# A change to a kernel

A Trainium2 kernel in raw Bass. Each change is traced through the code before it is run; then its result is given, and at the end why.

## The inputs

From the reference program:

~~~python
D_MODEL = 1024
BATCH = 1
SEQ = 256
DEPTH = 1
HEAD_DIM = 64
RWKV_HEADS = 12
RWKV_WIDTH = RWKV_HEADS * HEAD_DIM
DECAY_LORA = 64
ICLR_LORA = 64
GATE_LORA = 128
ATTN_GROUPS = ((128, 1), (512, 4), (2048, 16))
HEADS_PER_GROUP = 4
ATTN_HEADS = HEADS_PER_GROUP * len(ATTN_GROUPS)
ATTN_WIDTH = ATTN_HEADS * HEAD_DIM
ATTN_OUT_WIDTH = HEADS_PER_GROUP * HEAD_DIM
ATTN_BLOCK = 128
ROPE_THETA = 10000.0
D_FF = -(-8 * D_MODEL // (3 * 256)) * 256
SHIFT_WIDTH = 3 * RWKV_WIDTH + DECAY_LORA + ICLR_LORA + GATE_LORA
IN_WIDTH = SHIFT_WIDTH + 3 * ATTN_WIDTH + 2 * D_MODEL
NORM_EPS = 1e-6
GN_EPS = 64e-5
DEPTH_2 = 2
HEAD_DIM_2 = D_MODEL // 16
NSA_HEADS = 8
NSA_KV_GROUPS = 2
FOX_HEADS = 4
MOBA_HEADS = 4
MIX_WIDTH = (NSA_HEADS + FOX_HEADS + MOBA_HEADS) * HEAD_DIM_2
ROPE_DIM = HEAD_DIM_2 // 4
ROPE_THETA_2 = 500000.0
CMP_LEN = 32
CMP_STRIDE = 16
CMP_HIDDEN = 4 * HEAD_DIM_2
SLC_LEN = 64
SLC_TOPN = 8
WIN = 512
MOBA_BLOCK = 256
MOBA_TOPK = 3
QBLOCK = 128
def setup_inputs(seed=0):
    out = dict(first_inputs(seed))
    for name, value in second_inputs(seed + 1).items():
        if name != "x":
            out[name + "_2"] = value
    return out
def setup_inputs(seed=0):
    import zlib
    import numpy as np
    out = dict(_drawn_inputs(seed))
    spreads = {}
    factors = {'g_post_mix': 3.297,
     'w2': 8.0,
     'k_k': 3.583,
     'k_a': 2.856,
     'lnx_w': 4.956,
     'lnx_b': 8.0,
     'g_pre_ffn': 2.757,
     'g_post_ffn': 4.017,
     'norm_g_2': 3.259,
     'b_ada_2': 5.547,
     'fox_fbias_2': 64.0,
     'cmp_pos_2': 6.478}
    for name, (base, spread) in spreads.items():
        noise = np.random.default_rng([zlib.crc32(name.encode()), seed]).standard_normal(out[name].shape)
        drawn = base * np.exp(spread * noise) if base else spread * noise
        out[name] = __import__('jax').numpy.asarray(drawn.astype(out[name].dtype))
    for name, factor in factors.items():
        out[name] = (out[name] * factor).astype(out[name].dtype)
    return out
~~~

## The kernel

This version passes the check below. Parts that the changes do not touch are left out, as marked.

~~~python
import math
from contextlib import ExitStack
import numpy as np
import concourse.bass as bass
from concourse import mybir
F32 = mybir.dt.float32
F32R = mybir.dt.float32r
I32 = mybir.dt.int32
ACT = mybir.ActivationFunctionType
ALU = mybir.AluOpType
AX = mybir.AxisListType
P = 128
D = 1024
S = 256
NT = S // P
KD = D // P
FF = 2816
FC = FF // 256
# ... lines 19 to 27 left out
SLOT = 4096
# ... lines 29 to 44 left out
def columns(widths):
    at, out = 0, {}
    for name, w in widths:
        out[name] = (at, w)
        at += w
    return out, at
# ... lines 51 to 54 left out
IN2_WIDTHS = (512, 512, 512, 512, 512, 284)
# ... lines 56 to 112 left out
def k_tiles(w):
    kdim, n = w.shape
    return np.ascontiguousarray(np.asarray(w).reshape(kdim // P, P, n).transpose(1, 0, 2).reshape(P, -1))
def chunked(w, width=512):
    return np.stack([k_tiles(w[:, j:j + width]) for j in range(0, w.shape[1], width)])
def by_tile(w):
    return np.stack([np.concatenate([k_tiles(w[:, j + n * P:j + (n + 1) * P]) for n in range(4)], 1) for j in range(0, w.shape[1], 512)])
# ... lines 120 to 122 left out
def layout(inp):
# ... lines 124 to 140 left out
    first = np.concatenate([shift, q, k, v[:, :512]], 1)
    in2 = []
    for l in range(LAYERS):
        w = g["w_in_2"][l]
        nq = w[:, :512].reshape(D, 2, 4, HD).transpose(0, 2, 1, 3).reshape(D, 512)
        part = lambda a, b: w[:, a:b]
        chunks = [
            np.concatenate([part(512, 640), part(640, 768), part(768, 896), part(1024, 1152)], 1),
            nq,
            part(1304, 1816),
            part(2076, 2588),
# ... lines 152 to 158 stand in the diff
    down = [g["w_ffn_out"][0]] + [g["ffn_w2_2"][l, f] for l in range(LAYERS) for f in range(2)]
    up = [w.reshape(D, 2, FC, 256).transpose(2, 0, 1, 3).reshape(FC, KD, P, 512).transpose(0, 2, 1, 3).reshape(FC, P, SLOT) for w in up]
    down = [w.reshape(FC, 2, P, D).transpose(0, 2, 1, 3).reshape(FC, P, 2 * D) for w in down]
# ... lines 162 to 183 left out
G_LAYER = G_FFN1 + FC
MIX2_CHUNKS = 7
IN2_ORDER = (0, 4, 5, 1, 2, 3)
PER_LAYER = 2 * FC + MIX2_CHUNKS
class Steps:
    def __init__(self, engine, sem):
        self.engine, self.sem, self.base, self.n = engine, sem, 0, 0
# ... lines 191 to 193 left out
    def settle(self):
        self.engine.wait_ge(self.sem, self.base + self.n)
def wait(engine, sem, value):
    if isinstance(value, int) and value <= 0:
        return
    engine.wait_ge(sem, value)
def build(nc, T, out):
    with ExitStack() as ctx:
# ... lines 202 to 209 left out
        hT = sb("hT", [P, KD, S])
        ring = sb("ring", [P, 2, SLOT])
        ring_down = sb("ring_down", [P, 2, 2 * D])
        with nc.sbuf_tensor("scratch_split", [P, 3072], F32R) as scratch_split:
# ... lines 214 to 218 left out
        with nc.sbuf_tensor("row_split", [P, D], F32R) as row_split:
# ... lines 220 to 233 left out
        mx, nb, rs, ri = (sb(n, [P, 24]) for n in ("mx", "neg_max", "row_sum", "row_scale"))
        c2_row = sb("c2_row", [P, D])
        sums = sb("ada_sums", [P, 2, 4])
        ARENA = 24064
        with nc.sbuf_tensor("split", [P, 18432], F32R) as split:
            pass
        arena = sb("arena", [P, ARENA])
        h_hi, h_lo = (split[:, a:a + 2048].rearrange("p (k n) -> p k n", k=KD) for a in (0, 2048))
# ... lines 242 to 245 left out
        bank = [psum[:, b, :] for b in range(8)]
        early = side = ring_down[:].rearrange("p b n -> p (b n)")
        lora = early[:, 0:2 * RW]
        def K(name, a=0, b=None):
            if name in EARLY_AT:
                at, w = EARLY_AT[name]
                return early[:, at + a:at + (w if b is None else b)]
            at, w = CONST_AT[name]
            return const[:, at + a:at + (w if b is None else b)]
# ... lines 255 to 260 left out
        def places(start, *widths):
            out = []
            for w in widths:
                out.append(arena[:, start:start + w])
                start += w
            assert start <= ARENA, start
            return out
# ... lines 268 to 288 left out
        xn_flat = xn[:].rearrange("p t n -> p (t n)")
        kk = xn_flat[:, 0:1536]
# ... lines 291 to 304 left out
        h1_hi, h1_lo = (split[:, a:a + 2048].rearrange("p (k n) -> p k n", k=KD) for a in (5120, 7168))
        piece = [(scratch_split[:, 0:1024], scratch_split[:, 1024:2048]), (scratch_split[:, 2048:3072], row_split[:]), (split[:, 9216:10240], split[:, 16384:17408])]
        gate_raw = [row[:, j * S:(j + 1) * S] for j in range(4)] + [cos2[:], sin2[:], raw_all[:, 512:512 + S], scratch[:, 2568:2568 + S]]
        ada_slot = arena[:, 19712:23808].rearrange("p (b n) -> p b n", b=4)
# ... lines 309 to 318 stand in the diff
        gh = gh.rearrange("p (h n) -> p h n", h=2)
# ... lines 320 to 326 stand in the diff
        ident = K("ident")
        s_params, s_const, s_x, s_lora, s_layers, s_c = (sem(n + "_loaded") for n in ("params", "const", "x", "lora", "layers", "c"))
        slot_full = [sem("slot0_full"), sem("slot1_full")]
        down_full = [sem("down0_full"), sem("down1_full")]
        ada_used = sem("ada_used")
        w_high, w_low, piece_used = sem("w_high"), sem("w_low"), sem("piece_used")
# ... lines 333 to 346 left out
        cm_full = sem("cm_full")
        cm_evac = sem("cm_evac")
# ... lines 349 to 352 left out
        tm_full = sem("tm_full")
# ... lines 354 to 361 left out
        ht_act = sem("ht_act")
        ht_dve = sem("ht_dve")
        ht_plain = sem("ht_plain")
        row_full = sem("row_full")
        row_ready = sem("row_ready")
# ... lines 367 to 466 left out
        def full_count(g, more=0):
            return 16 * (g // 2 + 1) + 8 * more
# ... lines 469 to 480 left out
        T2, Q2, R2 = tiles(["rope2", "copy", "rope2", "rope2"] + ["rope2"] * 4 + ["copy"] * 4 + ["rope2"] * 4,
# ... lines 482 to 487 stand in the diff
        def since(base, k):
            return base + max(k, 0)
        def behind(base, k):
            return base + k if k > 0 else 0
        UNITS = []
# ... lines 493 to 505 left out
        S_BANK, T_BANK, O_BANK = ((2, 3), (0, 1)), (4, 5), (6, 7)
# ... lines 507 to 509 left out
        def _(sp):
            sp.dma_start(params[:], T["params"]).then_inc(s_params, 16)
            released = [None, None]
            def load(g, src, release):
                if released[0]:
                    wait(sp, *released[0])
                n = src.shape[-1]
                sp.dma_start(ring[:, g % 2, 0:n], src).then_inc(slot_full[g % 2], 16)
                released[:] = [released[1], release]
            def ffn_split(g, f, done=None):
                up, dn = 2 * FC * f, FC * f
                def step(c, i=0):
                    sp.wait_ge(up_low, up + 2 * (c - 1) + 2 * i)
                    sp.dma_start(ring[:, (g + c) % 2], T["up"][FC * f + c + i]).then_inc(slot_full[(g + c) % 2], 16)
# ... lines 524 to 552 left out
            def late_row(r):
                wait(sp, apart_used, r - 3)
                sp.dma_start(late_tile[r % 4], T["ada"][r // 4, :, (r % 4) * D:(r % 4 + 1) * D]).then_inc(apart_full[r % 4], 16)
            for c in range(9):
# ... lines 557 to 560 left out
                if c == 1:
                    sp.dma_start(early[:, 0:EARLY_N], T["early"]).then_inc(s_lora, 16)
                    sp.wait_ge(c_ready, 1)
                    sp.dma_start(c2_row[:], T["c_2"].broadcast_to([P, D])).then_inc(s_c, 16)
# ... lines 565 to 569 left out
            sp.dma_start(c_late, T["c"].broadcast_to([P, D])).then_inc(s_c, 16)
# ... lines 571 to 587 left out
            for l in range(LAYERS):
                g = G_LAYER + PER_LAYER * l
                ffn_split(g, 1 + 2 * l)
# ... lines 591 to 597 stand in the diff
                        sp.dma_start(side, T["cmp1"][2 * l + 1]).then_inc(side_loaded, 16)
                        sp.wait_ge(apart_used, 32 + 4 * ADA_PER_FFN * (2 * l + 2))
# ... lines 600 to 610 left out
            sp.wait_ge(s_out, 16 * NT)
        @block.tensor
        def _(pe):
            mm = pe.matmul
            def chunk(g, more=0):
                pe.wait_ge(slot_full[g % 2], full_count(g, more))
                return up_slot(g)
# ... lines 618 to 623 left out
            def gate_row(n, column, part=range(KD)):
                if part[0] == 0:
                    wait(pe, fin_read, 4 * n)
# ... lines 627 to 708 left out
            def tile(table, base, j, w, dst=None):
                wait(pe, cm_evac, since(base, j - 1))
                n = j % 4
                for k in range(KD):
                    last = mm(bank[4 + j % 2][:, 0:S] if dst is None else dst, w[:, k * 512 + n * P:k * 512 + n * P + P], hT[:, k, :],
                              start=(k == 0), stop=(k == KD - 1))
                last.then_inc(cm_full, 1)
            def rotate(table, base, rbase, j):
                kind, q, r, _ = table[j]
                if r is None:
                    return
                pe.wait_ge(cm_evac, base + j + 1)
                wait(pe, rope_used, since(rbase, r - 1))
                mm(bank[6 + r % 2][:, 0:S], K(kind), raw[:, q % 3, 1:S + 1], start=True, stop=True).then_inc(rope_full, 1)
            def first_projection():
                def split_of(j):
                    pe.wait_ge(w_low, j)
                    return piece[j % 3]
                w = chunk(G_MIX1)
                for j in range(len(T1)):
                    wait(pe, cm_evac, since(0, j - 1))
# ... lines 730 to 733 left out
                    else:
                        hi, lo = split_of(j)
# ... lines 736 to 740 left out
                    last.then_inc(cm_full, 1)
# ... lines 742 to 748 left out
                for p in range(32, 38):
                    width, deep, b, k0 = (512, 2, 0, 2 * (p - 32)) if p < 36 else (256, 4, 2, 4 * (p - 36))
                    hi, lo = split_of(p)
                    if p == 32:
                        pe.wait_ge(kn_clamped, 1)
                    for t in range(NT):
                        rows, dst = slice(t * P, (t + 1) * P), bank[b + t][:, 0:width]
# ... lines 756 to 760 left out
                        if k == KD - 1:
                            last.then_inc(tm_full, 1)
                    if p < 35:
# ... lines 764 to 774 stand in the diff
                for t in range(NT):
                    for h, w in enumerate((w0, side)):
                        for k in range(KD):
                            last = mm(bank[2 * t + h], lhs(k, t), w[:, k * 512:(k + 1) * 512], start=(k == 0), stop=(k == KD - 1))
                        last.then_inc(bank_full, 1)
            def early_gate(j):
                if j % 4 == 0:
                    early_gate.w = chunk(G_GATES + j // 4)
                if j != 1:
                    pe.wait_ge(cm_evac, CM_G + j)
                tile(TG, CM_G, j, early_gate.w, bank[3 if j == 1 else 0][:, 0:S])
            def attention1():
                def heads(i):
                    return [((4 * g + i) // 2, half(i % 2), (4 * g + i) * HD) for g in range(3)]
                def qk(i):
                    wait(pe, s1_max, i)
# ... lines 791 to 801 left out
                for i in range(4):
                    pe.wait_ge(s1_prob, i + 1)
                    wait(pe, s1_tr, 3 * i)
# ... lines 805 to 822 left out
            def rwkv():
# ... lines 824 to 900 left out
                def outputs(ps, lp):
                    scores, vkb = scores_of[ps % 2], vkbs[ps % 2]
                    for kind in range(3):
                        for h in range(2):
                            for e in range(2):
                                for r in range(2):
                                    m, rows = 4 * lp + 2 * h + e, half(r)
# ... lines 908 to 916 left out
                def tail(ps):
# ... lines 918 to 930 left out
                    for kind in range(3):
                        for lp in range(2):
                            for c, z, t in ((0, 0, None), (1, 0, 128), (2, 128, 256)):
                                for e in range(2):
                                    m = 4 * lp + 2 * (c // 2) + e
                                    rows, b = half(c % 2), bank[c % 2][half(e)]
# ... lines 937 to 971 left out
                pe.wait_ge(cm_evac, CM_G + 8)
# ... lines 973 to 991 left out
            def merge():
                w = chunk(G_GATES + 4)
                pe.wait_ge(cm_evac, CM_G + 16)
                for n in range(16):
# ... lines 996 to 999 left out
                    wait(pe, ym_read, n - 1)
# ... lines 1001 to 1007 left out
            def mixer2(l):
                n = 3 + 3 * l
# ... lines 1010 to 1035 stand in the diff
                for j in range(16):
                    for i, src in enumerate((cmp_side, side)):
                        for h in range(2):
                            q = slice(32 * (2 * i + h), 32 * (2 * i + h) + 32)
# ... lines 1040 to 1051 stand in the diff
                        mm(bank[3][half(e), 0:16], NOW("cmp_w2", h * HD, (h + 1) * HD), gh[:, h, e * 16:(e + 1) * 16],
                           start=(h == 0), stop=(h == 1), skip_group_check=True)
                for h in range(2):
                    last = mm(bank[3][:, 64:128], ghrep[:, h], NOW("cmp_w2", (2 + h) * HD, (3 + h) * HD),
                              start=(h == 0), stop=(h == 1), skip_group_check=True)
                last.then_inc(cmp2_full, 1)
                pe.wait_ge(lf_ready, l + 1)
# ... lines 1059 to 1069 stand in the diff
                    for j in range(4):
                        for e in range(2):
# ... lines 1072 to 1079 stand in the diff
                        pe.wait_ge(f_ready, l + 1)
                    if p == 1:
                        pe.wait_ge(cpt_ready, l + 1)
                    if p == 10:
                        pe.wait_ge(cm_out, qbase + Q2)
                    for qs, ks, at in ((slice(0, P), slice(0, P), 0), (slice(P, S), slice(0, S), P)):
                        width = ks.stop - ks.start
# ... lines 1087 to 1098 left out
                def turn(p):
                    for e in range(2):
                        u = 2 * p + e
# ... lines 1102 to 1108 stand in the diff
                    first = p == 0 or UNITS[2 * p - 2][0] != pair
                    final = LAST_OF_PAIR[pair] == p
                    dst = bank[O_BANK[pair % 2]]
                    if first:
                        wait(pe, o_ready, behind(8 * l, pair - 1))
# ... lines 1114 to 1119 left out
                    for a, b, t in ((0, S, 0), (P, S, 1)):
                        for e in range(2):
                            u, vc = (2 * p + e) % 4, UNITS[2 * p + e][4]
                            src = pt[:, u, 0:S] if t == 0 else pt[:, u, S:S + P]
# ... lines 1124 to 1139 stand in the diff
                    if i == 2:
                        rotate(T2, base, rbase, 15)
                        pe.wait_ge(cm_evac, base + 16)
                    if i == 3:
                        pe.wait_ge(rope_used, rbase + R2)
# ... lines 1145 to 1159 left out
            pe.wait_ge(row_ready, 1)
# ... lines 1161 to 1172 left out
        def _(act):
# ... lines 1174 to 1249 left out
            def channel_major(table, base, qbase, part=range(64)):
                for j, (kind, q, _, dest) in enumerate(table):
                    if j not in part:
                        continue
                    act.wait_ge(cm_full, base + j + 1)
                    if q is not None:
                        wait(act, cm_out, since(qbase, q - 2))
                        dest = raw[:, q % 3, 1:S + 1]
                    f(dest, bank[4 + j % 2][:, 0:S], ACT.Sigmoid if kind == "sigmoid" else ACT.Copy).then_inc(cm_evac, 1)
                    if table is T1 and j == KK_ROOT:
                        act.wait_ge(kn_clamped, 1)
                        f(norm_kk, norm_kk, ACT.Sqrt).then_inc(kn_sqrt, 1)
                    if table is T1:
                        high_piece(j + 3)
# ... lines 1264 to 1299 left out
            def rwkv():
# ... lines 1301 to 1337 left out
                for ps in range(PAIRS // 2):
                    beside = ps < PAIRS // 2 - 1
                    for j in range(len(LEVELS)):
                        for lp in range(2):
                            q = (ps * len(LEVELS) + j) * 2 + lp
                            act.wait_ge(w_full, q + 1)
                            wait(act, p_full, q - 1)
                            f(inv_w[:, 4 * lp:4 * lp + 4].rearrange("p m n -> p (m n)"), bank[lp][:, 0:S], ACT.Copy).then_inc(w_ready, 1)
# ... lines 1346 to 1351 left out
                    for lp in range(2):
                        act.wait_ge(nw_full, 2 * ps + lp + 1)
                        f(nw[:, 4 * lp:4 * lp + 4].rearrange("p m n -> p (m n)"), bank[lp], ACT.Copy, scale=-1.0).then_inc(nw_ready, 1)
# ... lines 1355 to 1357 left out
                    for step, z in ((0, 0), (1, 128)):
                        act.wait_ge(m_full, 2 * ps + step + 1)
                        f(state[:, :, step + 1], bank[1 - step][:, z:z + 128].rearrange("p (w n) -> p w n", w=2), ACT.Copy).then_inc(m_ready, 1)
                    act.wait_ge(yc_full, ps + 1)
                    f(ymix[:, ps * 512:(ps + 1) * 512].rearrange("p (w r n) -> p r w n", r=2, n=C),
                      psum[:, 2:4, 0:S].rearrange("p r (w n) -> p r w n", n=C), ACT.Copy).then_inc(pass_done, 1)
                for j in range(8):
                    f(sig[:, j * S:(j + 1) * S], gate_raw[j], ACT.Sigmoid)
                channel_major(TG, CM_G, 0, (8,))
                act.wait_ge(gn_dve, 2)
# ... lines 1368 to 1378 stand in the diff
                f(ftmp[:, 16:24], ftmp[:, 8:16], ACT.Exp).then_inc(fx_exp, 1)
                act.wait_ge(fx_exp, l + 1)
# ... lines 1381 to 1387 stand in the diff
                    act.wait_ge(s_max, U + i + 1)
# ... lines 1389 to 1398 stand in the diff
                f(cpt, bank[0][:, 0:S], ACT.Copy).then_inc(cpt_ready, 1)
                channel_major(T2, base, qbase, (14,))
                exps(1)
                channel_major(T2, base, qbase, (15,))
                for i in range(2, NP + 4):
                    if i < NP:
                        exps(i)
                    if 2 <= i < NP + 2:
                        p = i - 2
                        act.wait_ge(t_full, 2 * (U + p) + 2)
                        wait(act, pv_full, behind(U, p - 1))
                        f(pt[:, (2 * p + 1) % 4], bank[T_BANK[1]][:, 0:384], ACT.Copy).then_inc(t_ready[1], 1)
                    for pair, p in LAST_OF_PAIR.items():
                        if p + 4 == i:
                            act.wait_ge(pv_full, U + p + 1)
                            f(o2[:, pair * S:(pair + 1) * S], bank[O_BANK[pair % 2]][:, 0:S], ACT.Copy).then_inc(o_ready, 1)
# ... lines 1415 to 1419 left out
            act.wait_ge(ht_act, 1)
            act.wait_ge(ht_dve, 1)
            f(h1_hi, hT[:], ACT.Copy).then_inc(w_high, 1)
# ... lines 1423 to 1426 left out
            for i in range(4):
                act.wait_ge(tm_full, i + 1)
                a, b = ((0, 512), (512, 768))[i // 2]
                f(v1[:, i % 2, a:b], bank[i][:, 0:b - a], ACT.Copy).then_inc(tm_ready, 1)
# ... lines 1431 to 1434 left out
            act.wait_ge(cm_evac, CM_G + 9)
# ... lines 1436 to 1460 left out
        def _(dve):
# ... lines 1462 to 1620 left out
            def low_piece(j):
                c, n = (j // 4, j % 4) if j < 36 else (9, j - 36)
                hi, lo = piece[j % 3]
                dve.wait_ge(w_high, j)
                tt(lo, ring[:, (G_MIX1 + c) % 2, n * D:(n + 1) * D], hi.bitcast(F32), ALU.subtract).then_inc(w_low, 1)
            def kk_norms(j):
# ... lines 1627 to 1634 left out
                if j in KK_INVERTED:
                    dve.wait_ge(kn_sqrt, 1)
                    part = norm_kk[:, KK_INVERTED.index(j) * 512:KK_INVERTED.index(j) * 512 + 512]
                    dve.reciprocal(part, part).then_inc(kn_rec, 1)
            def channel_major(table, base, qbase, rbase, part=range(64)):
                for j, (kind, q, r, dest) in enumerate(table):
                    if j not in part:
                        continue
                    if table is T1:
                        low_piece(j + 3)
                    if kind == "shift":
                        dve.wait_ge(cm_pre, q + 1)
                        stt(dest, pre[:, q % 3], PR("mu", j, j + 1), raw[:, q % 3, 1:S + 1], ALU.mult, ALU.add).then_inc(cm_out, 1)
                    elif r is not None:
                        sin = K("sin1") if kind == "rope1" else sin2[:]
                        if kind == "rope2":
                            dve.wait_ge(trig_ready, 1)
                        dve.wait_ge(rope_full, rbase + r + 1)
                        tt(rot[:, r % 2], bank[6 + r % 2][:, 0:S], sin, ALU.mult).then_inc(rope_used, 1)
                        dve.wait_ge(rope_used, rbase + r + 1)
                        dve.wait_ge(cm_pre, qbase + q + 1)
                        tt(dest, rot[:, r % 2], pre[:, q % 3], ALU.add).then_inc(cm_out, 1)
                    if table is T1:
                        if j % 2:
                            ada_beside(j // 2)
                        kk_norms(j)
            def masked_max(dst, scores, mask, out):
                return dve.tensor_tensor_reduce(out=dst, in0=scores, in1=mask, scale=1.0, scalar=-3e38, op0=ALU.add, op1=ALU.max, accum_out=out)
# ... lines 1663 to 1687 left out
            def rwkv():
# ... lines 1689 to 1738 left out
                for ps in range(PAIRS // 2):
# ... lines 1740 to 1778 left out
                    for lp in range(2):
                        gt = krs[ps % 2][lp][:, :, 1].rearrange("p h (r n) -> p r h n", r=2)
# ... lines 1781 to 1798 left out
            def merge():
                dve.wait_ge(cm_evac, CM_G + 16)
                for n in range(16):
# ... lines 1802 to 1804 left out
                    else:
                        j = n - 8
                        wait(dve, ym_ready, j - 1)
# ... lines 1808 to 1817 left out
            def mod_rest(l):
# ... lines 1819 to 1821 left out
                v(stt(mod_scale[:, 1:3], mod3[:, 1:3, 1], 1.0, NOW("norm_g", KD, 3 * KD).rearrange("p (s k) -> p s k", s=2), ALU.add, ALU.mult))
                v(ts(mod_gate[:, 2], mod3[:, 2, 2], 0.5, None, ALU.mult))
                dve.tensor_copy(mod_gate[:, 1], mod3[:, 1, 2]).then_inc(mod_ready, 1)
# ... lines 1825 to 1831 stand in the diff
                for i in range(2):
                    for par in range(2):
                        h = half(par)
                        for g in range(2):
                            z = cm2[h, i * S:(i + 1) * S] if g == par else bank[i][h, 0:S]
                            pos = NOW("cmp_pos", 16 * i, 16 * i + 16)[h]
                            for jh in range(2):
                                zz = z.rearrange("p (r j q) -> p j r q", j=8, q=2)[:, :, jh:jh + 15, par]
                                last = tt(zb[h, i, 8 * jh:8 * jh + 8, g, 0:15], zz, pos[:, 8 * jh:8 * jh + 8].unsqueeze(2).broadcast_to([HD, 8, 15]), ALU.add)
# ... lines 1841 to 1846 stand in the diff
                v.settle()
# ... lines 1848 to 1853 stand in the diff
                v.settle()
                v(dve.reciprocal(g2sig, g2sig))
# ... lines 1856 to 1865 left out
                for h in range(2):
                    last = dve.tensor_copy(ghrep[:, h].rearrange("p (g r c) -> p g r c", g=2, r=4),
                                           bank[3][:, P + 64 + 32 * h:P + 96 + 32 * h].rearrange("p (g c) -> p g c", g=2).unsqueeze(2).broadcast_to([P, 2, 4, 16]))
# ... lines 1869 to 1874 stand in the diff
                tt(vblk, bank[3][:, 64:128].unsqueeze(1).broadcast_to([P, 8, HD]), K("cmp_block").unsqueeze(2).broadcast_to([P, 8, HD]),
                   ALU.mult).then_inc(cmp_ready, 1)
# ... lines 1877 to 1883 stand in the diff
                    v(tt(csm4[:, :, 4 * e:4 * e + 4], bank[e][:, 0:128].rearrange("p (t h c) -> p t h c", t=2, h=4),
                         K("cmp_add").rearrange("p (t c) -> p t c", t=2).unsqueeze(2).broadcast_to([P, 2, 4, 16]), ALU.add))
# ... lines 1886 to 1889 left out
                tt(csm3, csm3, cst[:, 0:16].unsqueeze(2).broadcast_to([P, 16, 16]), ALU.subtract).then_inc(cs_sub, 1)
# ... lines 1891 to 1901 left out
                tt(csm3, csm3, cst[:, 48:64].unsqueeze(2).broadcast_to([P, 16, 16]), ALU.mult).then_inc(cs_prob, 1)
                def maxima(i):
                    dve.wait_ge(s_full, U + i + 1)
                    wait(dve, t_full, 2 * behind(U, i - 2))
                    dve.memset(mx[:, 16:17], 0.0)
# ... lines 1907 to 1914 stand in the diff
                    c = 4 * (i % 3)
# ... lines 1916 to 1919 left out
                    else:
                        v(dve.reciprocal(ri[:, 12 + c:16 + c], rs[:, c:c + 4]))
# ... lines 1922 to 1927 stand in the diff
                channel_major(T2, base, qbase, rbase, (13,))
                maxima(1)
                channel_major(T2, base, qbase, rbase, (14, 15))
                for i in range(2, NP + 2):
# ... lines 1932 to 1937 left out
                    wait(dve, pv_full, behind(U, p - 1))
                    dve.tensor_copy(pt[:, (2 * p) % 4], bank[T_BANK[0]][:, 0:384]).then_inc(t_ready[0], 1)
# ... lines 1940 to 1949 left out
            stt(mod_scale[:, 0], mod3[:, 0, 1], 1.0, PR("g_norm", 0, KD), ALU.add, ALU.mult).then_inc(mod_ready, 1)
            dve.wait_ge(mod_ready, 1)
            modulate(0, 0, False)
            dve.wait_ge(w_high, 1)
            tt(h1_lo, hT[:], h1_hi.bitcast(F32), ALU.subtract).then_inc(w_low, 1)
# ... lines 1955 to 1999 left out
        def _(pool):
            g = Steps(pool, pool_step)
            tt, ts = pool.tensor_tensor, pool.tensor_scalar
            def channel_major(table, base, qbase, part=range(64)):
                for j, (kind, q, _, _) in enumerate(table):
                    if q is None or j not in part:
                        continue
                    pool.wait_ge(cm_evac, base + j + 1)
                    wait(pool, cm_out, since(qbase, q - 2))
                    if kind == "shift":
                        tt(pre[:, q % 3], raw[:, q % 3, 0:S], raw[:, q % 3, 1:S + 1], ALU.subtract).then_inc(cm_pre, 1)
                    else:
                        if kind == "rope2":
                            pool.wait_ge(trig_ready, 1)
                        cos = K("cos1") if kind == "rope1" else cos2[:]
                        tt(pre[:, q % 3], raw[:, q % 3, 1:S + 1], cos, ALU.mult).then_inc(cm_pre, 1)
                    if table is T1 and j == KK_SQUARED:
                        pool.wait_ge(kk0_ready, 1)
                        tt(norm_kk, kk, kk, ALU.mult).then_inc(sq_ready, 1)
                    if table is T1 and j == KK_DONE:
                        pool.wait_ge(kn_rec, 3)
                        tt(kk, kk, norm_kk, ALU.mult).then_inc(kk_ready, 1)
# ... lines 2022 to 2032 left out
            def rwkv():
# ... lines 2034 to 2064 left out
                def first(ps):
# ... lines 2066 to 2113 left out
            for l in range(LAYERS):
                add(2 + 3 * l)
                channel_major(T2, CM_2 + 16 * l, Q1 + Q2 * l, range(14))
                for p in range(NP):
                    if p == 1:
                        channel_major(T2, CM_2 + 16 * l, Q1 + Q2 * l, range(14, 16))
                    pool.wait_ge(r_scale, NP * l + p + 1)
# ... lines 2121 to 2127 stand in the diff
                add(4 + 3 * l)
# ... lines 2129 to 2140 left out
~~~

## The check

Each version is built for the chip and then run in the instruction-level simulator with its race detector on. The run must end, and the outputs must be finite and agree with the reference within bounds. A version can fail by a data race, a semaphore race, a deadlock, NaN or inf, wrong values, a read of memory that it has not written, or a refusal by the build. The simulator fills memory that was never written with NaN and refuses most reads of bytes that still belong to an earlier tile.

## Change 1, to the kernel above

~~~diff
--- before.py
+++ after.py
@@ -152,7 +152,7 @@
             np.concatenate([part(896, 1024), part(1152, 1280), part(1816, 2072)], 1),
             np.concatenate([part(2588, 2844), part(1280, 1304), part(2072, 2076)], 1),
         ]
-        in2.append(np.concatenate([k_tiles(c) for c in chunks], 1))
+        in2.append(np.concatenate([by_tile(c)[0] if i in (1, 2, 3) else k_tiles(c) for i, c in enumerate(chunks)], 1))
     w_out2 = g["w_out_2"].copy()
     w_out2[:, :512] = g["w_out_2"][:, :512].reshape(LAYERS, 2, 4, HD, D).transpose(0, 2, 1, 3, 4).reshape(LAYERS, 512, D)
     up = [g["w_ffn_in"][0]] + [g["ffn_w13_2"][l, f] for l in range(LAYERS) for f in range(2)]
@@ -309,10 +309,13 @@
         posf, ang, turns, pos_i, late0, late1, c_late = places(19968, S, S, S, S, D, D, D)
         late_tile = [late0, late1, xn[:, 0], xn[:, 1]]
         pos_i = pos_i.bitcast(I32)
-        (cm2, v2, gh, ghrep, kcmp, vblk, csm, cpt, f_pos, f_neg, g2sig, ftmp, cst, gt) = places(
-            0, 4096, 1592, 64, 256, 16, 512, 256, 256, 256, 256, 48, 48, 64, P)
-        o2 = arena[:, 12288:14336]
-        pb, pt = places(14336, 6 * 384, 4 * 384)
+        cm2, v2, pb_last = places(12288, 4096, 1592, 384)
+        gt, = places(23808, P)
+        vblk, csm, cpt, f_pos, f_neg, ghrep, gh, kcmp, g2sig, ftmp, cst = (
+            xn_flat[:, a:a + w] for a, w in columns(tuple(enumerate((512, 256, 256, 256, 256, 256, 64, 16, 48, 48, 64))))[0].values())
+        o2, pt = places(6144, 2048, 4 * 384)
+        pb = [arena[:, 10240 + b * 384:10240 + (b + 1) * 384] for b in range(5)] + [pb_last]
+        piece2 = [(split[:, a:a + 1024], split[:, a + 1024:a + 2048]) for a in (4096, 6144, 8192)]
         zb, lf8 = places(18432, 1024, 256)
         v2 = v2.rearrange("p (t n) -> p t n", t=NT)
         zb = zb.rearrange("p (i j g c) -> p i j g c", i=2, j=16, g=2)
@@ -320,7 +323,6 @@
         ghrep = ghrep.rearrange("p (h n) -> p h n", h=2)
         vblk = vblk.rearrange("p (h n) -> p h n", h=8)
         lf8 = lf8.rearrange("p (t n) -> p t n", t=2)
-        pb = pb.rearrange("p (b n) -> p b n", b=6)
         pt = pt.rearrange("p (b n) -> p b n", b=4)
         g2sig = g2sig.rearrange("p (t n) -> p t n", t=2)
         cmp_side = arena[:, 19712:23808]
@@ -482,6 +484,9 @@
                            [cm2[:, j * S:(j + 1) * S] for j in range(16)])
         KK_SCALED, KK_SQUARED, KK_SUMMED, KK_CLAMPED, KK_ROOT, KK_INVERTED, KK_DONE = 13, 14, 17, 19, 20, (23, 25, 27), 29
         CM_G, CM_2 = len(T1), len(T1) + len(TG)
+        PIECES2 = 20
+        def low_at(l, p):
+            return 37 + (PIECES2 + 1) * l + 2 + p
         DONE_MIX1, DONE_FFN1, DONE_A, DONE_MIX2, DONE_B, PER_LAYER_DONE = 0, 4, 7, 10, 14, 10
         def split_index(n):
             return n - 1 - (n - 1) // 3
@@ -591,7 +596,7 @@
                 g += FC
                 for c, part in enumerate(IN2_ORDER):
                     a, w = IN2_AT[part], 8 * IN2_WIDTHS[part]
-                    used = (cm_full, 48 + 16 * l + 4 * (part + 1)) if part < 4 else (tm_full, 4 + 4 * l + 2 * (part - 3))
+                    used = (w_low, low_at(l, 4 * c - 1)) if c else (cm_full, 48 + 16 * l + 4)
                     load(g + c, T["in2"][l, :, a:a + w], used)
                     if c == 1:
                         sp.wait_ge(down_done, FC * (2 + 2 * l))
@@ -764,11 +769,6 @@
                         last.then_inc(piece_used, 1)
                     if p == 32:
                         rotate(T1, 0, 0, len(T1) - 1)
-            def token_half(w, width, b, t):
-                for k in range(KD):
-                    last = mm(bank[b][:, 0:width], hT[:, k, t * P:(t + 1) * P], w[:, k * width:(k + 1) * width],
-                              start=(k == 0), stop=(k == KD - 1))
-                last.then_inc(tm_full, 1)
             def project(g, lhs, sides):
                 w0 = chunk(g)
                 pe.wait_ge(side_loaded, 16 * sides)
@@ -1010,26 +1010,53 @@
                 g = G_LAYER + PER_LAYER * l + FC
                 base, qbase, rbase, U = CM_2 + 16 * l, Q1 + Q2 * l, R1 + R2 * l, NP * l
                 wait_ht(n)
-                def tiles_of(part, w, *js):
+                def split_of(p):
+                    pe.wait_ge(w_low, low_at(l, p))
+                    return piece2[p % 3]
+                def tiles_of(*js):
                     for j in js:
-                        tile(T2, base, j, w)
+                        wait(pe, cm_evac, since(base, j - 1))
+                        hi, lo = split_of(j + 4)
+                        dst = bank[4 + j % 2][:, 0:S]
+                        for k in range(KD):
+                            c = slice(k * P, (k + 1) * P)
+                            mm(dst, hi[:, c], h_hi[:, k], start=(k == 0), stop=False, skip_group_check=True)
+                            mm(dst, hi[:, c], h_lo[:, k], start=False, stop=False, skip_group_check=True)
+                            last = mm(dst, lo[:, c], h_hi[:, k], start=False, stop=(k == KD - 1), skip_group_check=True)
+                        last.then_inc(cm_full, 1)
                         if j % 4:
                             rotate(T2, base, rbase, j - 1)
-                w = chunk(g + IN2_ORDER.index(0))
-                tiles_of(0, w, 0, 1, 2, 3)
-                w = chunk(g + IN2_ORDER.index(4))
-                token_half(w, 512, 4, 0)
-                rotate(T2, base, rbase, 3)
-                token_half(w, 512, 5, 1)
-                pe.wait_ge(row_ready, n + 1)
+                def token_piece(p, width, b):
+                    hi, lo = split_of(p)
+                    for t in range(NT):
+                        rows, dst = slice(t * P, (t + 1) * P), bank[b + t][:, 0:width]
+                        for kk in range(2):
+                            k, c = 2 * (p % 4) + kk, slice(kk * width, (kk + 1) * width)
+                            mm(dst, h_hi[:, k, rows], hi[:, c], start=(k == 0), stop=False, skip_group_check=True)
+                            mm(dst, h_lo[:, k, rows], hi[:, c], start=False, stop=False, skip_group_check=True)
+                            last = mm(dst, h_hi[:, k, rows], lo[:, c], start=False, stop=(k == KD - 1), skip_group_check=True)
+                        if p % 4 == 3:
+                            last.then_inc(tm_full, 1)
+                    if p % 4 < 3:
+                        last.then_inc(piece_used, 1)
+                w = chunk(g)
+                for j in range(4):
+                    tile(T2, base, j, w)
+                    if j:
+                        rotate(T2, base, rbase, j - 1)
                 pe.wait_ge(cm_out, qbase + 1)
                 for i in range(2):
                     last = mm(bank[i][:, 0:S], K("swap"), cm2[:, i * S:(i + 1) * S], start=True, stop=True)
                 last.then_inc(swap_full, 1)
-                w = chunk(g + IN2_ORDER.index(5))
+                pe.wait_ge(cm_evac, base + 4)
+                for p in range(4):
+                    token_piece(p, 512, 4)
+                    if p == 0:
+                        rotate(T2, base, rbase, 3)
                 pe.wait_ge(rope_used, rbase + 3)
-                for t in range(NT):
-                    token_half(w, IN2_WIDTHS[5], 6 + t, t)
+                for p in range(4, 8):
+                    token_piece(p, IN2_WIDTHS[5], 6)
+                pe.wait_ge(row_ready, n + 1)
                 pe.wait_ge(side_loaded, 16 * (2 * l + 2))
                 pe.wait_ge(cmp_loaded, 16 * (l + 1))
                 pe.wait_ge(zb_ready, l + 1)
@@ -1040,12 +1067,11 @@
                             last = mm(bank[2][q, 0:P], zb[:, i, j].rearrange("p g c -> p (g c)"), src[:, j * S + h * P:j * S + h * P + P],
                                       start=(j == 0), stop=(j == 15), skip_group_check=True)
                 last.then_inc(cmp_full, 1)
-                w = chunk(g + IN2_ORDER.index(1))
                 pe.wait_ge(tm_ready, 4 + 4 * l + 4)
-                tiles_of(1, w, 4)
+                tiles_of(4)
                 pe.wait_ge(gelu_ready, l + 1)
                 pe.transpose(bank[3][:, P:2 * P], gt, ident).then_inc(cmp2_full, 1)
-                tiles_of(1, w, 5)
+                tiles_of(5)
                 pe.wait_ge(ghrep_ready, l + 1)
                 for e in range(2):
                     for h in range(2):
@@ -1059,11 +1085,10 @@
                 mm(bank[2][:, 0:P], lf8[:, 0], K("tri"), start=True, stop=True)
                 mm(bank[2][:, P:S], lf8[:, 0], K("ones"), start=True, stop=False, skip_group_check=True)
                 mm(bank[2][:, P:S], lf8[:, 1], K("tri"), start=False, stop=True, skip_group_check=True).then_inc(f_full, 1)
-                tiles_of(1, w, 6, 7)
-                w = chunk(g + IN2_ORDER.index(2))
-                tiles_of(2, w, 8)
+                tiles_of(6, 7)
+                tiles_of(8)
                 rotate(T2, base, rbase, 7)
-                tiles_of(2, w, 9)
+                tiles_of(9)
                 pe.wait_ge(cmp_ready, l + 1)
                 pe.wait_ge(cm_out, qbase + 7)
                 for t in range(NT):
@@ -1072,8 +1097,7 @@
                             last = mm(bank[e][:, t * 64 + j * 16:t * 64 + (j + 1) * 16], cm2[half(e), (4 + j) * S + t * P:(4 + j) * S + (t + 1) * P],
                                       kcmp[half(e), 0:16], start=True, stop=True)
                 last.then_inc(cs_full, 1)
-                tiles_of(2, w, 10, 11)
-                w = chunk(g + IN2_ORDER.index(3))
+                tiles_of(10, 11)
                 def qk(p):
                     wait(pe, s_max, behind(U, p - 1))
                     if p == 0:
@@ -1102,7 +1126,7 @@
                         pe.wait_ge(p_ready, 2 * U + u + 1)
                         wait(pe, t_ready[e], behind(U, p))
                         for n in range(3):
-                            last = pe.transpose(bank[T_BANK[e]][:, n * P:(n + 1) * P], pb[:, u % 6, n * P:(n + 1) * P], ident)
+                            last = pe.transpose(bank[T_BANK[e]][:, n * P:(n + 1) * P], pb[u % 6][:, n * P:(n + 1) * P], ident)
                         last.then_inc(t_full, 1)
                 def pv(p):
                     pair, _, _, _, _, gate, _ = UNITS[2 * p]
@@ -1124,16 +1148,16 @@
                             last = mm(dst[half(e), a:b], v2[:, t, vc:vc + HD], src, start=(first and gate is None and t == 0), stop=(final and t == 1),
                                       skip_group_check=True)
                     last.then_inc(pv_full, 1)
-                tiles_of(3, w, 12)
+                tiles_of(12)
                 qk(0)
-                tiles_of(3, w, 13)
+                tiles_of(13)
                 pe.wait_ge(cs_prob, l + 1)
                 for t in range(NT):
                     last = pe.transpose(bank[0][:, t * P:(t + 1) * P], csm[:, t * P:(t + 1) * P], ident)
                 last.then_inc(cst_full, 1)
-                tiles_of(3, w, 14)
+                tiles_of(14)
                 qk(1)
-                tiles_of(3, w, 15)
+                tiles_of(15)
                 for i in range(2, NP + 3):
                     if i < NP:
                         qk(i)
@@ -1368,11 +1392,38 @@
                 f(sq, sq, ACT.Sqrt).then_inc(gn_sd, 1)
             def mixer2(l):
                 base, qbase, U = CM_2 + 16 * l, Q1 + Q2 * l, NP * l
-                channel_major(T2, base, qbase, range(0, 4))
-                for i, (c0, c1) in enumerate(((0, 512), (512, 796))):
+                n, g = 3 + 3 * l, G_LAYER + PER_LAYER * l + FC
+                def high_piece2(p):
+                    c, width = 1 + p // 4, 2 * IN2_WIDTHS[5] if 4 <= p < 8 else D
+                    if p % 4 == 0:
+                        act.wait_ge(slot_full[(g + c) % 2], full_count(g + c))
+                    used = p - 3
+                    if used >= 8:
+                        act.wait_ge(cm_full, base + used - 4 + 1)
+                    elif used >= 0 and used % 4 == 3:
+                        act.wait_ge(tm_full, 4 + 4 * l + 2 * (used // 4 + 1))
+                    elif used >= 0:
+                        act.wait_ge(piece_used, 3 + 6 * l + 3 * (used // 4) + used % 4 + 1)
+                    f(piece2[p % 3][0][:, 0:width], ring[:, (g + c) % 2, (p % 4) * width:(p % 4 + 1) * width], ACT.Copy).then_inc(w_high, 1)
+                def token_out(i):
+                    c0, c1 = ((0, 512), (512, 796))[i]
                     for t in range(NT):
                         act.wait_ge(tm_full, 4 + 4 * l + 2 * i + t + 1)
                         f(v2[:, t, c0:c1], bank[4 + 2 * i + t][:, 0:c1 - c0], ACT.Copy).then_inc(tm_ready, 1)
+                channel_major(T2, base, qbase, (0,))
+                act.wait_ge(ht_act, n + 1)
+                act.wait_ge(ht_dve, n + 1)
+                f(h_hi, hT[:], ACT.Copy).then_inc(w_high, 1)
+                for j in range(1, 4):
+                    channel_major(T2, base, qbase, (j,))
+                    high_piece2(j - 1)
+                for p in range(3, 7):
+                    high_piece2(p)
+                token_out(0)
+                for p in range(7, 10):
+                    high_piece2(p)
+                token_out(1)
+                high_piece2(10)
                 act.wait_ge(tm_ready, 8 + 4 * l)
                 f(g2sig, v2[:, :, 768:792], ACT.Exp, scale=-1.0).then_inc(gate_exp, 1)
                 act.wait_ge(fx_neg, l + 1)
@@ -1381,7 +1432,9 @@
                 f(ftmp[:, 24:32], ftmp[:, 16:24], ACT.Ln, bias=1.0).then_inc(fx_ln, 1)
                 act.wait_ge(cmp_full, l + 1)
                 f(gt, bank[2][:, 0:P], ACT.Gelu_apprx_tanh).then_inc(gelu_ready, 1)
-                channel_major(T2, base, qbase, range(4, 11))
+                for j in range(4, 11):
+                    channel_major(T2, base, qbase, (j,))
+                    high_piece2(j + 7)
                 act.wait_ge(cs_sub, l + 1)
                 f(csm, csm, ACT.Exp, scale=SCALE).then_inc(cs_exp, 1)
                 def exps(i):
@@ -1389,10 +1442,12 @@
                     c = 4 * (i % 3)
                     for e in range(2):
                         for q, (a, b) in enumerate(((0, P), (P, 384))):
-                            part = pb[:, (2 * i + e) % 6, a:b]
+                            part = pb[(2 * i + e) % 6][:, a:b]
                             last = f(part, part, ACT.Exp, bias=nb[:, c + 2 * e + q:c + 2 * e + q + 1], scale=SCALE, accum_out=rs[:, c + 2 * e + q:c + 2 * e + q + 1])
                     last.then_inc(p_raw, 1)
-                channel_major(T2, base, qbase, range(11, 13))
+                for j in range(11, 13):
+                    channel_major(T2, base, qbase, (j,))
+                    high_piece2(j + 7)
                 exps(0)
                 channel_major(T2, base, qbase, (13,))
                 act.wait_ge(cst_full, l + 1)
@@ -1825,7 +1880,19 @@
                 dve.wait_ge(mod_ready, 4 + 2 * l)
             def mixer2(l):
                 base, qbase, rbase, U = CM_2 + 16 * l, Q1 + Q2 * l, R1 + R2 * l, NP * l
-                channel_major(T2, base, qbase, rbase, range(0, 4))
+                first = G_LAYER + PER_LAYER * l + FC
+                def low_piece2(*ps):
+                    for p in ps:
+                        c, width = 1 + p // 4, 2 * IN2_WIDTHS[5] if 4 <= p < 8 else D
+                        hi, lo = (a[:, 0:width] for a in piece2[p % 3])
+                        dve.wait_ge(w_high, low_at(l, p))
+                        tt(lo, ring[:, (first + c) % 2, (p % 4) * width:(p % 4 + 1) * width], hi.bitcast(F32), ALU.subtract).then_inc(w_low, 1)
+                dve.wait_ge(w_high, low_at(l, -1))
+                tt(h_lo, hT[:], h_hi.bitcast(F32), ALU.subtract).then_inc(w_low, 1)
+                channel_major(T2, base, qbase, rbase, (0,))
+                low_piece2(0, 1)
+                channel_major(T2, base, qbase, rbase, (2,))
+                low_piece2(2, 3)
                 dve.wait_ge(swap_full, l + 1)
                 dve.wait_ge(cm_evac, base + 2)
                 dve.wait_ge(pool_zero, 3)
@@ -1841,6 +1908,9 @@
                                 if not (i == 1 and par == 1 and g == 1 and jh == 1):
                                     v(last)
                 last.then_inc(zb_ready, 1)
+                low_piece2(4, 5)
+                channel_major(T2, base, qbase, rbase, (3,))
+                low_piece2(6, 7, 8, 9)
                 dve.wait_ge(tm_ready, 8 + 4 * l)
                 xf = ftmp[:, 0:8].rearrange("p (t n) -> p t n", t=2)
                 v(tt(xf, v2[:, :, 792:796], NOW("fox_bias").unsqueeze(1).broadcast_to([P, 2, 4]), ALU.add))
@@ -1848,6 +1918,7 @@
                 v(ts(ftmp[:, 32:40], ftmp[:, 0:8], -1.0, None, ALU.mult))
                 v.settle()
                 tt(ftmp[:, 8:16], ftmp[:, 0:8], ftmp[:, 32:40], ALU.min).then_inc(fx_neg, 1)
+                low_piece2(10)
                 v(ts(ftmp[:, 40:48], ftmp[:, 0:8], 0.0, 1 / SCALE, ALU.min, ALU.mult))
                 dve.wait_ge(gate_exp, l + 1)
                 v(ts(g2sig, g2sig, 1.0, None, ALU.add))
@@ -1869,6 +1940,7 @@
                     if h == 0:
                         v(last)
                 last.then_inc(ghrep_ready, 1)
+                low_piece2(11)
                 channel_major(T2, base, qbase, rbase, (4,))
                 dve.wait_ge(cmp2_full, 2 * l + 2)
                 v(dve.tensor_copy(kcmp, bank[3][:, 0:16]))
@@ -1877,7 +1949,10 @@
                 dve.wait_ge(f_full, l + 1)
                 v(dve.tensor_copy(f_pos, bank[2][:, 0:S]))
                 ts(f_neg, bank[2][:, 0:S], -1.0, None, ALU.mult).then_inc(f_ready, 1)
-                channel_major(T2, base, qbase, rbase, range(5, 8))
+                for j in range(5, 8):
+                    low_piece2(j + 7)
+                    channel_major(T2, base, qbase, rbase, (j,))
+                low_piece2(15, 16)
                 dve.wait_ge(cs_full, l + 1)
                 csm4 = csm.rearrange("p (t h c) -> p t h c", t=2, h=8)
                 for e in range(2):
@@ -1907,8 +1982,8 @@
                     c = 4 * (i % 3)
                     for e in range(2):
                         b = bank[S_BANK[i % 2][e]]
-                        v(masked_max(pb[:, (2 * i + e) % 6, 0:P], b[:, 0:P], K("causal", P, S), mx[:, c + 2 * e:c + 2 * e + 1]))
-                        v(masked_max(pb[:, (2 * i + e) % 6, P:384], b[:, P:384], K("causal"), mx[:, c + 2 * e + 1:c + 2 * e + 2]))
+                        v(masked_max(pb[(2 * i + e) % 6][:, 0:P], b[:, 0:P], K("causal", P, S), mx[:, c + 2 * e:c + 2 * e + 1]))
+                        v(masked_max(pb[(2 * i + e) % 6][:, P:384], b[:, P:384], K("causal"), mx[:, c + 2 * e + 1:c + 2 * e + 2]))
                     v.settle()
                     ts(nb[:, c:c + 4], mx[:, c:c + 4], -SCALE, None, ALU.mult).then_inc(s_max, 1)
                 def scales(i):
@@ -1922,6 +1997,7 @@
                         v.settle()
                         tt(ri[:, c:c + 4].rearrange("p (e t) -> p e t", e=2), ri[:, 12 + c:16 + c].rearrange("p (e t) -> p e t", e=2),
                            g2sig[:, :, gate:gate + 13:12].rearrange("p t e -> p e t"), ALU.mult).then_inc(r_scale, 1)
+                low_piece2(17, 18, 19)
                 maxima(0)
                 channel_major(T2, base, qbase, rbase, (12,))
                 scales(0)
@@ -2121,7 +2197,7 @@
                     c = 4 * (p % 3)
                     for e in range(2):
                         for q, (a, b) in enumerate(((0, P), (P, 384))):
-                            part, s = pb[:, (2 * p + e) % 6, a:b], c + 2 * e + q
+                            part, s = pb[(2 * p + e) % 6][:, a:b], c + 2 * e + q
                             last = tt(part, part, ri[:, s:s + 1].broadcast_to([P, b - a]), ALU.mult)
                         last.then_inc(p_ready, 1)
                 add(3 + 3 * l)
~~~

### Trace

1. Hunks in order.
- Layout: `in2` parts 1, 2, 3 go tile-major through `by_tile(c)[0]`; parts 0, 4, 5 stay `k_tiles`.
- Buffers: `cm2`, `v2`, `pb_last` move to arena 12288 on, `gt` to 23808, eleven small tiles into `xn_flat`, `o2`/`pt` to 6144, five `pb` tiles to 10240; new `piece2` in `split` 4096 to 10240.
- Counts: `PIECES2`, `low_at`.
- SP: ring releases on `w_low`.
- PE: `token_half` removed; split tiles and token pieces; `row_ready` wait moved down.
- ACT: `h_hi` copy and `high_piece2`. DVE: `h_lo` and `low_piece2`. ACT, DVE, PE and Pool index `pb` as a list.

2. Space and aliasing. `cm2` 12288–16384, `v2` to 17976, `pb_last` to 18360, below `zb` at 18432. `pb` 0..4 ends at 10240+1920=12160. `o2` 6144–8192, `pt` to 9728. `gt` 23808–23936 is inside 24064 and above `cmp_side`, which ends at 23808. The `xn_flat` widths sum to 2032 of 2048, and the value order matches the names. `arena` takes the address of the released `split`, so `o2`/`pt` share bytes with `piece2[1]` and `piece2[2]`.

3. Is `pt` or `o2` written while a piece is live? The last pieces are 17 (slot 2), 18 (slot 0) and 19 (slot 1), read by tiles 13, 14, 15. `pt` is written behind `t_full`, which PE raises in `turn`, issued after `tiles_of(15)`. The Trainium skill's TensorE page has matmuls complete in program order. Tile 15 itself waited `w_low` of piece 19, so the DVE reads are finished too. `o2` follows `pv_full`, later still. Closed.

4. Do `gt` and the `xn` tiles hit live data? `gt` lies over `c_late` (23040–24064). `cmp_side` already overwrites part of `c_late` behind the `apart_used` wait, and `gt` is written after `cmp_full`, which PE reaches after `cmp_loaded`. The first `xn` tiles written, `g2sig` and `ftmp`, wait `tm_ready` 8+4l, behind PE's token work and therefore behind the transposes feeding hT. The next norm's `xn` follows the projection of `o2`. `zb` and `lf8`, the tiles above the split region, do not move, so a once-only zero fill there would survive.

5. Data order. `by_tile` gives four blocks of 8×128=1024 columns, so piece j+4 is tile j: piece 8 is block 0 of part 1, and pieces 12 and 16 start parts 2 and 3. Chunk 1 (part 4) holds k pairs of 1024, and chunk 2 (part 5) pairs of 2·284=568. `k = 2*(p%4)+kk` agrees. New operands are F32R pairs from ACT Copy and DVE subtract, with outputs of at most 512 columns per bank: legal.

6. Counter base. Mixer 1 makes one `h1` increment plus pieces. Waiting `w_high` at j for piece j means pieces start at 2, so 2..37 is 36, plus 1 is 37. A mixer2 layer adds 1+20=21. `low_at(0,-1)`=38 is h, `low_at(0,0)`=39 is piece 0, `low_at(1,-1)`=59=37+21+1. Good. `piece_used`: mixer 1 gives p=32, 33, 34, so 3; each layer adds p=0,1,2,4,5,6, so 6, matching `3 + 6 * l`. `tm_full` begins at 4 and adds 4 per layer, as before.

7. Piece reuse. ACT piece 3 waits `piece_used` 4 (piece 0 used). Piece 6 waits `tm_full` 6 (piece 3, both t). Piece 7: used=4 waits 3+3+0+1=7. Piece 10 waits `tm_full` 8. Piece 11: used=8 waits `cm_full` base+5, tile 4. Piece 19: used=16 waits base+13, tile 12. DVE's `lo` write waits for that same high piece, so it inherits the PE release. Order on both engines is 0..19, each once.

8. Ring release. For c=1 the release is `low_at(l,3)`, the last reader of chunk 1; c=5 gives 19. `w_low` also implies ACT's read through `w_high`. c=0 keeps `cm_full` base+4. Chunk 3 waits piece 3 low, chunk 4 piece 7, chunk 5 piece 11, all of which precede need.

9. Is there a cycle early on? PE runs tiles 0..3 plain, swap, then piece 0. DVE: h_lo, rope 0, low 0 and 1, rope 2 (rotated inside PE's j=3 trip), low 2 and 3, zb, low 4 and 5, rope 3, low 6..9. PE rotates 3 after piece 0, and piece 4 waits `rope_used` rbase+3 from DVE's rope 3, which comes before low 6. High 6 needs piece 3 used, and low 3 precedes it. High 8 and 9 need pieces 5 and 6, whose lows are earlier on DVE. High 10 needs `tm_full` 8; DVE raises `fx_neg` before low 10, and ACT issues high 10 before waiting `fx_neg`. No cycle.

10. Middle and end. Low 11 needs tile 4, which needs low 8. Rope 4's rotate is in tile 5 (piece 9). Low 12, rope 5 (in tile 6, piece 10), low 13, rope 6 (tile 7, piece 11), low 14 (tile 7 done), rope 7 after tile 8 (piece 12). Low 15 and 16 need tiles 8 and 9, pieces 12 and 13, and precede DVE's wait on `cs_full`. ACT's high 17 needs tile 10, piece 14, before `cs_sub`. High 18 and 19 need tiles 11 and 12, pieces 15 and 16. Then low 17..19, while `qk(0)` has not yet needed DVE's maxima. It closes.

11. PSUM. Token pieces 0..3 use banks 4 and 5 behind `cm_evac` base+4; `rotate(…, 3)` has r=2, bank 6, and pieces 4..7 in banks 6 and 7 wait for its read. Tile 4 waits `tm_ready` 8+4l. Each bank's `start` comes at k=0 only, with no other group opened there meanwhile.

12. Swap now writes banks 0 and 1 before `row_ready`. If the row sat there, would its evacuation be unordered? The row's banks are left out. Its reader is ACT or DVE, since Pool cannot read PSUM, and it must run before those engines' mixer2 work, or the old wait ahead of swap would have blocked. Swap waits DVE's `cm_out` and follows `rotate`'s wait on ACT's `cm_evac`, each later on its own FIFO queue. That orders it either way.

13. hT split. ACT waits `ht_act` and `ht_dve` n+1; mixer 1 waits 1 and 1 for n=0. Whether every norm increments each once stands in left-out lines. DVE's h_lo follows `w_high` 38.

14. After mixer2, the next FFN writes `split`. If it splits weights before the projection has finished reading `o2`, the new `o2` place could clash. Those lines are left out; the old `v2` and `cm2` also lay in low `split`, which limited how early such writes could start, though not as late as the projection.

15. Nothing printed fails. The riskiest new access is the piece slots shared with `pt`/`o2`, closed by `t_full` following tile 15. The residual doubt is steps 13 and 14. Forecast: it passes.

Verdict before the run: it passes the check (chance of passing: 72 in 100).

### Result

The version passed the check. It also gave the right result on a Trainium2 chip.

## Why change 1 passed

A near version failed with a data race:

~~~text
RaceCondition: Single-core race (core 0)
READ(ring) without proper synchronization with prior op WRITE(ring) that updates slot1_full to 352, but this READ only waited on slot1_full >= 336. The prior op is SDMA packets on HWDGE queue of SP (qSPDynamicHW) engines 0,1,2,3,4,5,6,7,8,9,10,11,12,13,14,15 (#187 on engine 0).
Prior Instruction I-440 :  SP DMACopy wait:S[w_low]>=42 out=[dt.float32@ring_set+4096:[[8192, 128], [1, 4096]]] in=[dt.float32@in_in2_set+4096:[[22752, 128], [1, 4096]]] queue=qSPDynamicHW mode=Copy oob_is_err=True cce_op=AluOpType.bypass single_packet=False ant_dge_precooked=True  update:S[slot1_full]+=16
[cut]
~~~

From that version to this one:

~~~diff
--- before.py
+++ after.py
@@ -1881,5 +1881,5 @@
             def mixer2(l):
                 base, qbase, rbase, U = CM_2 + 16 * l, Q1 + Q2 * l, R1 + R2 * l, NP * l
-                g = G_LAYER + PER_LAYER * l + FC
+                first = G_LAYER + PER_LAYER * l + FC
                 def low_piece2(*ps):
                     for p in ps:
@@ -1887,5 +1887,5 @@
                         hi, lo = (a[:, 0:width] for a in piece2[p % 3])
                         dve.wait_ge(w_high, low_at(l, p))
-                        tt(lo, ring[:, (g + c) % 2, (p % 4) * width:(p % 4 + 1) * width], hi.bitcast(F32), ALU.subtract).then_inc(w_low, 1)
+                        tt(lo, ring[:, (first + c) % 2, (p % 4) * width:(p % 4 + 1) * width], hi.bitcast(F32), ALU.subtract).then_inc(w_low, 1)
                 dve.wait_ge(w_high, low_at(l, -1))
                 tt(h_lo, hT[:], h_hi.bitcast(F32), ALU.subtract).then_inc(w_low, 1)
~~~

The place that could most easily break is the ring slot in DVE's `low_piece2`. It is a closure, so Python looks up `first` at each call. In the same `mixer2` the `zb` code runs `for g in range(2):`, which leaves `g` at 1. The name `first` survives that loop.

The near version used `g`. Before the loop, pieces 0 to 3 read the right slot. `low_piece2(4, 5)` follows it, so for c=2 the slot became (1+2)%2 = 1.

The message fits. The DMA waits `w_low` >= 42, which is `low_at(0, 3)` = 37+2+3. `load` takes the release of two loads earlier, so this is c=3, and it writes ring offset 4096, slot 1. The true base is therefore even and c=2 belongs in slot 0. The reader knew only `slot1_full` 336, one DMA short of 352. It is likely piece 4's subtract; the message is cut before the reader is named, but only these lines differ.

The deciding rule comes from the code: a closure sees the last value of an enclosing name. The wrong slot would also hold the wrong weights (values not run). With `PER_LAYER` = 29 the base for l=1 is odd, so 1 would give the right parity there.

In the passing version the high and low passes read one slot, and the `w_low` releases guard it.

The trace in hindsight. The forecast was right. Steps 6 to 8 carried it: counts 37 and 21, piece reuse, and the ring releases, all of which recount correctly. Step 8 asked when a slot is freed, but no step evaluated `(first + c) % 2` or asked whether its name keeps its value until the later calls, which is where the near version broke. Step 15 named the piece slots shared with `pt` and `o2` as riskiest instead. Steps 12, 13 and 14 rested partly on left-out lines, as did step 4 for the next norm. The clean simulator run settles those doubts for the simulated run, and the reported right chip result shows no harm there.

To carry over. When a change adds a helper closure that builds buffer indices from an enclosing variable, check every later loop in that function for the same name and recompute the slot for a call made after the loop.
